# A change to a kernel

A Trainium2 kernel in Tile for eight cores. Each change is traced through the code before it is run; then its result is given, and at the end why.

## The inputs

From the reference program:

~~~python
D_MODEL = 1024
BATCH = 1
SEQ = 256
DEPTH = 2
GRID_W = 64
CTX_LEN = 256
N_MIXERS = 2
N_HYENA = (DEPTH + N_MIXERS - 1) // N_MIXERS
N_MLSTM = DEPTH // N_MIXERS
N_SUB = 3
N_MOD = 3 * N_SUB
D_FF = 2816
NORM_EPS = 1e-6
POS_BASE = 10000.0
HY_ORDER = 2
HY_SHORT = 3
HY_EMB = 33
HY_BANDS = (HY_EMB - 1) // 2
HY_FILT_HIDDEN = 64
HY_DECAY_SLOW = -math.log(1e-2) / 1.5
HY_DECAY_FAST = -math.log(1e-2) / 0.3
ML_INNER = 2 * D_MODEL
ML_HEADS = 4
ML_HEAD_DIM = ML_INNER // ML_HEADS
ML_QKV_BLOCK = 4
ML_CONV = 3
ML_CHUNK = 64
ML_NORM_EPS = 1e-5
ML_FGATE_BIAS_LO = 3.0
ML_FGATE_BIAS_HI = 6.0
kernel_name = 'hyena_mlstm_macaron_dit'
~~~

## The kernel

This version passes the check below. Parts that the changes do not touch are left out, as marked.

~~~python
import math
import numpy as np
import ml_dtypes
from concourse import mybir
import concourse.bass as bass
ACT = mybir.ActivationFunctionType
ALU = mybir.AluOpType
AX = mybir.AxisListType
ET = mybir.EngineType
BF = mybir.dt.bfloat16
F32 = mybir.dt.float32
A8 = ("core_a", "core_b", "hbm")
A4 = ("core_a", "core_b")
RG = [list(range(8))]
def input_shard_spec():
    return {
# ... lines 17 to 29 left out
        "ml_conv_b": (None, A4),
        "ml_norm_g": (None, A4),
        "ml_skip": (None, A4),
# ... lines 33 to 39 stand in the diff
    d, n = 1024, 256
    quarter = d // 4
    omega = 1.0 / (10000.0 ** (np.arange(quarter, dtype=np.float64) / quarter))
# ... lines 43 to 47 left out
    emb = np.concatenate([np.broadcast_to(re[:, None], (rows, 64, d // 2)),
                          np.broadcast_to(ce[None], (rows, 64, d // 2))], -1).reshape(n, d)
    t["pos"] = np.concatenate([emb.T, np.tile(np.eye(128), (8, 1))], 1).astype(np.float32)
    tt = np.arange(n, dtype=np.float64)
# ... lines 52 to 57 stand in the diff
    th = 2 * math.pi * np.outer(tt, f) / 512
    C = np.cos(th)
    S = np.sin(th)
    ny = (-1.0) ** tt
    SI = -S.copy()
    SI[:, 0] = ny
    dft = np.concatenate([C, SI], 1)
# ... lines 65 to 77 left out
    for half in range(2):
# ... lines 79 to 83 left out
    sel = np.zeros((32, 2, 34), np.float32)
# ... lines 85 to 90 left out
    s2 = np.zeros((2, 258), np.float32)
    s2[0, 0:128] = 1
    s2[1, 128:256] = 1
# ... lines 94 to 100 stand in the diff
    nc = tc.nc
    V, SC, PE, GP, SP = nc.vector, nc.scalar, nc.tensor, nc.gpsimd, nc.sync
    T = {k: nc.inline_tensor(v, name="tbl_" + k) for k, v in _tables().items()}
    pid = nc.partition_id(engines=[ET.SP, ET.DVE])
    head = pid // 2
    half = pid % 2
    SYNC = mybir.DependencyInfo(mybir.DependencyClass.Sync, mybir.DependencyReason.DATA)
    MS = {ET.PE, ET.SP, ET.Activation, ET.DVE}
    with tc.manual_schedule(engines=MS), tc.sbuf_pool(name="const", bufs=1) as cp, tc.sbuf_pool(name="work", bufs=2) as wk, \
# ... lines 110 to 117 stand in the diff
            return pt.tile(shape, dt, name=name, tag="tr")
        clk = {"t": 0.0, "last": None, "bytes": 0.0}
        def mm(out, lhsT, rhs, start, stop, n):
# ... lines 121 to 127 stand in the diff
            for _ in range(min(n, len(pending))):
                if pending[0][2] and pending[0][2] not in passed:
                    return
                key, fn, _ = pending.pop(0)
                clk["bytes"] += max(SIZE.get(key, 0.27), 0.1)
                d = fn()
                if inst is not None:
                    tc.add_manual_dep(d.ins, inst.ins.name, SYNC, reason="pace")
# ... lines 136 to 139 left out
        def load(key, out, in_, after=None):
            pending.append((key, lambda: dma(out, in_, SIZE.get(key, 0.27), 1.1), after))
        recent = []
        def dma(out, in_, size=0.0, limit=None):
            d = SP.dma_start(out=out, in_=in_)
            if limit:
                tot = size
                for q, n in reversed(recent):
                    tot += n
                    if tot > limit:
                        tc.add_manual_dep(d.ins, q.ins.name, SYNC, reason="depth")
                        break
            recent.append((d, size))
            return d
        cs = ct([128, 2], BF, "cs")
        ada = [ct([128, 9216], BF, "ada")] * 2
        idb = ct([128, 128], BF, "idb")
        vp = ct([67, 128], BF, "vp")
        xs = ct([128, 2, 2, 128], BF, "xs")
        posid = ct([128, 384], F32, "posid")
        posr = posid[:, 0:256]
        idf = posid[:, 256:384]
        wi = [ct([128, 2, 8, 352], BF, "wi%d" % i) for i in range(2)] * 2
        wo = [ct([128, 3, 1024], BF, "wo%d" % i) for i in range(2)] * 2
# ... lines 164 to 166 left out
        fv = ct([64, 4], BF, "fv")
        feats = ct([33, 256], F32, "feats")
# ... lines 169 to 181 stand in the diff
        msk = ct([128, 2, 256], BF, "msk")
        sel = ct([32, 2, 34], F32, "sel")
        s2 = ct([2, 258], F32, "s2")
        bgi = ct([2, 1], BF, "bgi")
        bgf = ct([34, 1], BF, "bgf")
# ... lines 187 to 199 stand in the diff
        dma(fv[:, 2:4], ins["hy_f_freq"][0].rearrange("o k -> k o"))
        dma(xs[:, 1], ins["ctx"][0].rearrange("(i p) f -> p i f", p=128))
        dma(fw2b[:], ins["hy_f_w2"][0])
# ... lines 203 to 217 left out
        for g in range(2):
            for h in range(2):
                load("wi0", *q_wi(0, g, h))
            if g == 0:
                load("fl", w3[0:64], ins["hy_f_w3"][0].rearrange("k (j n) -> k j n", n=1024)[:, :, sl])
                load("fl", w3[64:65], ins["hy_f_b3"].rearrange("o (j n) -> o j n", n=1024)[:, :, sl])
        q_wo(0)
# ... lines 225 to 231 stand in the diff
        load("vp", vp[28:31, :], ins["hy_b_in"].rearrange("o (j n) -> (o j) n", n=1024)[:, sl])
        load("vp", vp[31:34, :], ins["hy_conv_b"].rearrange("o (j n) -> (o j) n", n=1024)[:, sl])
        load("vp", vp[34:43, :], ins["hy_conv_w"].rearrange("o w (j n) -> (o w j) n", n=1024)[:, sl])
        load("vp", vp[43:55, :], ins["ml_conv_w"].rearrange("o w (t n) -> (o w t) n", n=128))
        load("vp", vp[55:59, :], ins["ml_conv_b"].rearrange("o (t n) -> (o t) n", n=128))
        load("vp", vp[59:63, :], ins["ml_norm_g"].rearrange("o (t n) -> (o t) n", n=128))
        load("vp", vp[63:67, :], ins["ml_skip"].rearrange("o (t n) -> (o t) n", n=128))
# ... lines 239 to 245 stand in the diff
        q_ffn(1)
        for j in range(9):
            load("ada1", ada[1][:, 1024 * j:1024 + 1024 * j], ins["ada_w"][1][:, 1024 * j:1024 + 1024 * j], "m0")
        q_ffn(2)
        load("mlc", bdm[:], T["bdm"][:].rearrange("p (a b) -> p a b", b=4))
        for i, nm in enumerate(("ml_w_q", "ml_w_k", "ml_w_v")):
# ... lines 252 to 258 left out
        load("mlc", bgi[:], bg[:, 0, bass.ds(head, 1)])
        load("mlc", bgf[32:34, :], bg[:, 1, bass.ds(head, 1)])
        usrc = ins["ml_w_up"][0].rearrange("(k p) n -> p k n", p=128)
# ... lines 262 to 268 stand in the diff
        mhalf = ct([128, 2], F32, "mhalf")
        V.memset(mhalf[:], -0.5)
        def xchg(stream, parts):
            outs_ = [p[0] for p in parts]
            with tc.collective(replica_groups=RG, shared_outs=outs_, sems=len(parts), stream=stream) as cc:
                incs = []
                for s, (o, i, kw) in zip(cc.sems, parts):
                    incs.append(cc.remote_dma_broadcast_einops(o, i, remote_sem=s, **kw))
                for s, inc, (o, i, kw) in zip(cc.sems, incs, parts):
                    cc.wait_inc(s, inc, acquire=[o])
        def copy_any(i, out, in_):
            if i % 2:
                return SC.copy(out=out, in_=in_)
            return V.tensor_copy(out=out, in_=in_)
# ... lines 283 to 289 stand in the diff
            return vt2[:, r:r + n]
        def ada_send(l, c0, n, key):
            need(key)
            p = mm_ps("adap")
            pv = p[:, 0:n * 16].rearrange("p (n s c) -> p n s c", s=8, c=2)
# ... lines 295 to 317 left out
        CI = {"L": 0, "C": 1}
        hs = {}
        G = {}
# ... lines 321 to 369 stand in the diff
            def gv(f, g):
# ... lines 371 to 377 stand in the diff
                M = 128 if f < 2 else 96
                pp = [pre[f], gv(f, 1)] if first else [gv(f, 0), gv(f, 1)]
# ... lines 380 to 413 stand in the diff
            fvf = ct([64, 4], F32, "fvf")
            V.tensor_copy(out=fvf[:], in_=fv[:])
# ... lines 416 to 424 left out
            for layer in range(2):
# ... lines 426 to 436 left out
                if layer == 0:
                    h1 = ct([64, 256], F32, "h1f")
                    SC.activation(h1[:], w[:], ACT.Sin)
                    cur, wgt = h1, w2f
                else:
# ... lines 442 to 449 stand in the diff
                V.tensor_tensor(out=hk[:, t].rearrange("p a n -> p (a n)"), in0=p[:], in1=hc["wins"][t][:], op=ALU.mult)
            for o in range(2):
# ... lines 452 to 454 left out
            ks = ct([128, 2, 2, 2, 128], BF, "ks")
# ... lines 456 to 493 left out
            dgh = ct([128, 3, 3, 128], BF, "dgh")
# ... lines 495 to 497 left out
            cbn = ct([128, 2], F32, "cbn")
            V.tensor_tensor(out=cbn[:], in0=vcol(31, 2), in1=nrm[:], op=ALU.mult)
# ... lines 500 to 509 stand in the diff
            rs = rstd(nm, sr)
            xp = wt([128, 3, 258], BF, "hxp" + nm)
            GP.memset(xp[:, :, 0:1], 0.0)
            GP.memset(xp[:, :, 257:258], 0.0)
            bt = wt([128, 3], F32, "hbt" + nm)
# ... lines 515 to 547 left out
            for o in range(2):
# ... lines 549 to 576 left out
                py = mm_ps("py")
# ... lines 578 to 581 left out
                zn = wt([128, 256], BF, "zn" + nm)
                V.tensor_tensor(out=zn[:], in0=a[:], in1=xo[:, o], op=ALU.mult)
                z = zn[:]
            zg = wt([128, 8, 256], BF, "rv" + nm)
            xchg(nm, [(zg[:], z, dict(repeat="R p f -> S p R f"))])
            ensure("m0c")
# ... lines 588 to 593 stand in the diff
                mm(po[:, 0:256], hwo[:, k, :], zg[:, k, :], k == 0, k == 7, 256)
            h2 = wt([128, 256], F32, "h" + nm)
# ... lines 596 to 601 stand in the diff
            for i in range(3):
                for t in range(4):
                    V.tensor_tensor(bd[:, i, t], wqr[:, i, t].unsqueeze(1).to_broadcast([128, 32, 4]), bdm[:], op=ALU.mult)
            dgm = ct([128, 4, 3, 128], BF, "dgm")
# ... lines 606 to 608 left out
            xm = ct([128, 4, 2, 258], BF, "xm", "hwi")
# ... lines 610 to 626 left out
            for hf in range(2):
                V.tensor_scalar(out=gw[:, :, :, hf, :], in0=gp[:, 0:128].rearrange("p (a di h) -> p a h di", a=8, h=4), scalar1=0.5, scalar2=None, op0=ALU.mult)
            bgif = ct([2, 1], F32, "bgif")
# ... lines 630 to 645 stand in the diff
            def up(t):
                p = ps_[t] = mm_ps("xm")
                for k in range(8):
                    mm(p[:, 0:257], wup[:, 0, k, 128 * t:128 * t + 128], ev[:, k, 0:257], k == 0, k == 7, 257)
            def evac(t):
                p = ps_[t]
                bt = wt([128, 1], F32, "mbt" + nm)
                V.tensor_copy(out=bt[:], in_=p[:, 256:257])
                t1 = wt([128, 256], BF, "t1" + nm)
                V.tensor_tensor(out=t1[:], in0=p[:, 0:256], in1=rb[:], op=ALU.mult)
                SC.activation(xm[:, t, b, 1:257], t1[:], ACT.Identity, bias=bt[:])
            def conv(t):
                q = mm_ps("mcv")
                for w in range(3):
                    mm(q[:, 0:256], dgm[:, t, w, :], xm[:, t, b, w:w + 256], w == 0, w == 2, 256)
                SC.activation(xc[:, t, 256 * b:256 * b + 256], q[:, 0:256], ACT.Silu, bias=vcol(55 + t))
            up(0)
            up(1)
            rb = ml["rb" + nm] = bcast(nm, rs)
            evac(0)
            evac(1)
            yield 0
            up(2)
            evac(2)
            conv(0)
            yield 0
            up(3)
            evac(3)
# ... lines 674 to 681 stand in the diff
                yield from gen
            ensure("m0a" if nm == "L" else "hC")
            pq = payload(nm, G["gs00"], G["m0a"][:, 0, c:c + 1])
            yield 0.9
            yield from ffn(nm, 0, *pq, lambda: (ensure("m0b"), G["g00"][:, c:c + 1])[1])
            pq = payload(nm, G["gs01"], G["m0b"][:, 1, c:c + 1])
# ... lines 688 to 690 left out
            pq = payload(nm, G["gs02"], G["m0c"][:, 1, c:c + 1])
# ... lines 692 to 700 left out
        done = set()
        def background():
# ... lines 703 to 766 left out
            yield ("at", 65.0)
            yield from ml_prep()
# ... lines 769 to 777 stand in the diff
                del gens[n], ready[n]
                return
            ready[n] = y[1] if isinstance(y, tuple) else clk["t"] + y
            pump(None, 1000)
        def ensure(ev):
            while ev not in done:
                advance("B")
        advance("B")
# ... lines 786 to 911 stand in the diff
        V.bn_aggr(out=mv[:], in_=st6[:])
        ve = ct([128, 1], F32, "ve")
# ... lines 914 to 967 stand in the diff
~~~

## The check

Each version is built for the chip and then run in the instruction-level simulator with its race detector on. The run must end, and the outputs must be finite and agree with the reference within bounds. A version can fail by a data race, a semaphore race, a deadlock, NaN or inf, wrong values, a read of memory that it has not written, or a refusal by the build. The simulator fills memory that was never written with NaN and refuses most reads of bytes that still belong to an earlier tile. Tile gives a tile its slot at its first write; tiles of one tag take their slots in the order in which the code first writes them, while other ready work may be reordered; a deadlock over slots is found when the kernel is built.

## Change 1, to the kernel above

~~~diff
--- before.py
+++ after.py
@@ -33,7 +33,7 @@
         "ml_w_q": (None, A4, None, None),
         "ml_w_k": (None, A4, None, None),
         "ml_w_v": (None, A4, None, None),
-        "ml_w_down": (None, None, A8),
+        "ml_w_down": (None, A4, None),
     }
 def _tables():
     t = {}
@@ -52,6 +52,7 @@
     tn = tt / (n - 1)
     bands = np.linspace(1e-4, 15, 16)
     ang = (2 * math.pi / n) * tt[:, None] * bands[None]
+    t["idb"] = np.eye(128)
     t["feats"] = np.ascontiguousarray(np.concatenate([tn[:, None], np.cos(ang), -np.sin(ang)], -1).T).astype(np.float32)
     t["ntn"] = np.ascontiguousarray(-tn.reshape(2, 128).T).astype(np.float32)
     f = np.arange(256, dtype=np.float64)
@@ -94,7 +95,7 @@
     s2[0, 256] = 1
     s2[1, 257] = 1
     t["s2"] = s2
-    for k in ("dft", "kdft", "idft", "bdm", "msk"):
+    for k in ("dft", "kdft", "idft", "bdm", "idb", "msk"):
         t[k] = np.ascontiguousarray(t[k]).astype(ml_dtypes.bfloat16)
     return t
 def kernel(tc, ins, outs):
@@ -110,8 +111,14 @@
             tc.psum_pool(name="ps", bufs=6) as ps, tc.psum_pool(name="pt", bufs=2) as pt:
         def ct(shape, dt, name, tag=None):
             return cp.tile(shape, dt, name=name, tag=tag or name)
+        ONE = ("ev", "rv", "sb", "zg", "hi", "hx", "fa", "fr", "fw", "ks", "wi", "ss", "sr", "pa", "pb", "pc", "pd",
+               "za", "zn", "zt", "hb", "yf", "sq", "SD", "gs", "gr", "gf", "gi", "gl", "hf", "fo")
         def wt(shape, dt, name, bufs=None, tag=None):
-            return wk.tile(shape, dt, name=name, tag=tag or name, bufs=bufs or (1 if (tag or name)[:2] in ("ev", "rv", "sb", "zg", "hi", "hx", "fa", "fr", "fw", "ks", "wi", "ss", "sr", "pa", "pb", "pc", "pd", "za", "zn", "zt", "hb", "yf", "sq") else 2))
+            if tag is None:
+                tag = name
+                if name[-1] in "PQ" and name[:-1] != "h":
+                    tag = name[:-1] + {"P": "L", "Q": "C"}[name[-1]]
+            return wk.tile(shape, dt, name=name, tag=tag, bufs=bufs or (1 if tag[:2] in ONE else 2))
         def mm_ps(name="mm"):
             return ps.tile([128, 512], F32, name=name, tag="mm")
         def tr_ps(shape, dt, name="tr"):
@@ -121,7 +128,7 @@
             clk["last"] = PE.matmul(out, lhsT, rhs, start=start, stop=stop)
             clk["t"] += max(n, 60) / 2100.0 + 0.003
         SIZE = {"wi0": 0.36, "wi1": 0.36, "wi2": 0.36, "wi3": 0.36, "fl": 0.05, "vp": 0.03, "mlc": 0.05,
-                "hwi": 0.5, "hwo": 0.5, "wdn": 1.0, "wup": 0.52}
+                "hwi": 0.5, "hwo": 0.5, "wdn": 0.27, "wup": 0.52}
         pending = []
         passed = set()
         def pump(inst, n=1):
@@ -169,13 +176,14 @@
         ntn = ct([128, 2], F32, "ntn")
         w3 = ct([65, 4, 128], BF, "w3")
         dcy = ct([128, 4, 128], BF, "dcy")
-        dft = ct([128, 2, 512], BF, "dft")
+        hyA = ct([128, 4096], BF, "hyA")
+        dft = hyA[:, 0:1024].rearrange("p (a b) -> p a b", a=2)
         kdft = ct([128, 2, 384], BF, "kdft")
-        idft = ct([128, 4, 256], BF, "idft")
+        idft = hyA[:, 1024:2048].rearrange("p (a b) -> p a b", a=4)
         hwi = ct([128, 3, 8, 128], BF, "hwi")
         hwo = ct([128, 8, 128], BF, "hwo")
         wup = ada[0][:, 0:8192].rearrange("p (a k n) -> p a k n", a=2, k=8)
-        wdn = ct([128, 16, 128], BF, "wdn")
+        wdn = hyA[:].rearrange("p (a b) -> p a b", a=4)
         bdm = ct([128, 32, 4], BF, "bdm")
         wqr = ct([128, 3, 4, 4], BF, "wqr")
         wgl = ct([128, 3, 4, 16], BF, "wgl")
@@ -187,13 +195,14 @@
         sl = bass.ds(pid * 128, 128)
         dma(cs[:, 0:1], ins["c"].rearrange("o k -> k o"))
         dma(cs[:, 1:2], ins["c_ctx"][:].unsqueeze(1))
+        dma(idb[:], T["idb"][:])
+        dma(xs[:, 0], ins["x"][0].rearrange("(i p) f -> p i f", p=128))
         dma(ada[0][:, 0:2048], ins["ada_w"][0][:, 0:2048])
+        dma(vp[18:24, :], ins["norm_g"].rearrange("l s n -> (l s) n"))
+        dma(vp[0:18, :], ins["ada_b"].rearrange("l (j n) -> (l j) n", n=1024)[:, sl])
+        dma(posid[:], T["pos"][sl, :])
         dma(dcy[:], ins["hy_log_decay"][0].rearrange("a b n -> (a b) n").unsqueeze(0).to_broadcast([128, 4, 128]))
         dma(ntn[:], T["ntn"][:])
-        dma(xs[:, 0], ins["x"][0].rearrange("(i p) f -> p i f", p=128))
-        dma(posid[:], T["pos"][sl, :])
-        dma(vp[18:24, :], ins["norm_g"].rearrange("l s n -> (l s) n"))
-        dma(vp[0:18, :], ins["ada_b"].rearrange("l (j n) -> (l j) n", n=1024)[:, sl])
         dma(fw1b[:], ins["hy_f_w1"][0])
         dma(feats[:], T["feats"][:])
         dma(fv[:, 0:1], ins["hy_f_b1"].rearrange("o k -> k o"))
@@ -225,7 +234,7 @@
         for j in range(2, 5):
             load("ada0a", ada[0][:, 1024 * j:1024 + 1024 * j], ins["ada_w"][0][:, 1024 * j:1024 + 1024 * j])
         load("kdft", kdft[:], T["kdft"][:].rearrange("p (a b) -> p a b", a=2))
-        load("dft", dft[:], T["dft"][:].rearrange("p (a b) -> p a b", a=2))
+        load("dft", dft, T["dft"][:].rearrange("p (a b) -> p a b", a=2))
         load("vp", vp[24:25, :], ins["final_g"][:].unsqueeze(0))
         load("vp", vp[25:26, :], ins["hy_b_out"][:, :])
         load("vp", vp[26:28, :], ins["hy_skip"][0])
@@ -239,7 +248,7 @@
         hsrc = ins["hy_w_in"][0].rearrange("(k p) n -> p k n", p=128)
         for j in range(3):
             load("hwi", hwi[:, j], hsrc[:, :, bass.ds(pid * 128 + 1024 * j, 128)])
-        load("idft", idft[:], T["idft"][:].rearrange("p (a b) -> p a b", a=4))
+        load("idft", idft, T["idft"][:].rearrange("p (a b) -> p a b", a=4))
         for j in range(5, 9):
             load("ada0b", ada[0][:, 1024 * j:1024 + 1024 * j], ins["ada_w"][0][:, 1024 * j:1024 + 1024 * j])
         load("hwo", hwo[:], ins["hy_w_out"][0].rearrange("(k p) n -> p k n", p=128))
@@ -262,7 +271,8 @@
         for j in range(2):
             for h in range(2):
                 load("wup", wup[:, j, 4 * h:4 * h + 4], usrc[:, 4 * h:4 * h + 4, bass.ds(head * 512 + 2048 * j, 512)], "m1")
-        load("wdn", wdn[:], ins["ml_w_down"][0].rearrange("(k p) n -> p k n", p=128))
+        for j in range(4):
+            load("wdn", wdn[:, j], ins["ml_w_down"][0][128 * j:128 * j + 128], "hyC")
         q_ffn(3)
         onesb = ct([128, 1], BF, "onesb")
         V.memset(onesb[:], 1.0)
@@ -283,7 +293,6 @@
         silc = ct([128, 2], BF, "silc")
         SC.activation(silc[:], onesb[:].to_broadcast([128, 2]), ACT.Silu)
         SC.activation(silc[:], cs[:], ACT.Silu)
-        V.tensor_copy(out=idb[:], in_=idf)
         vt = ct([128, 67], F32, "vt")
         vt2 = ct([128, 67], F32, "vt2")
         def vcol(r, n=1):
@@ -321,49 +330,55 @@
         def payload(nm, gs, shift):
             h = hs[nm]
             c = CI[nm]
-            pl = wt([128, 258], BF, "pl" + nm)
-            V.tensor_scalar(out=pl[:, 0:256], in0=h[:], scalar1=gs[:, c:c + 1], scalar2=None, op0=ALU.mult)
-            V.tensor_copy(out=pl[:, 256:258], in_=shift.to_broadcast([128, 2]))
-            sq = wt([128, 256], BF, "sq" + nm)
+            n = h.shape[1]
+            pl = wt([128, n + 2], BF, "pl" + nm)
+            V.tensor_scalar(out=pl[:, 0:n], in0=h[:], scalar1=gs[:, c:c + 1], scalar2=None, op0=ALU.mult)
+            V.tensor_copy(out=pl[:, n:n + 2], in_=shift.to_broadcast([128, 2]))
+            ev = wt([128, 8, n + 2], BF, "ev" + nm)
+            xchg(nm, [(ev[:], pl[:], dict(repeat="R p f -> S p R f"))])
+            sq = wt([128, n], BF, "sq" + nm)
             SC.activation(sq[:], h[:], ACT.Square)
-            return pl, sq
-        def send(nm, pl, sq):
+            return ev, sq
+        def send(nm, sq):
+            nt = sq.shape[1] // 128
             sp = tr_ps([128, 2], F32, "ssp")
-            for i in range(2):
+            for i in range(nt):
                 mm(sp[:, i:i + 1], sq[:, 128 * i:128 * i + 128], onesb[:], True, True, 1)
-            ss = wt([128, 2], F32, "ss" + nm)
-            V.tensor_copy(out=ss[:], in_=sp[:])
-            ev = wt([128, 8, 258], BF, "ev" + nm)
-            sr = wt([128, 8, 2], F32, "sr" + nm)
-            xchg(nm, [(ev[:], pl[:], dict(repeat="R p f -> S p R f")),
-                      (sr[:], ss[:], dict(repeat="R p i -> S p R i"))])
-            return ev, sr
+            ss = wt([128, nt], F32, "ss" + nm)
+            V.tensor_copy(out=ss[:], in_=sp[:, 0:nt])
+            sr = wt([128, 8, nt], F32, "sr" + nm)
+            xchg(nm + "s", [(sr[:], ss[:], dict(repeat="R p i -> S p R i"))])
+            return sr
         def rstd(nm, sr):
-            xx = wt([128, 2], F32, "xx" + nm)
+            nt = sr.shape[2]
+            xx = wt([128, nt], F32, "xx" + nm)
             V.tensor_reduce(out=xx[:], in_=sr[:].rearrange("p r i -> p i r"), axis=AX.X, op=ALU.add)
             V.tensor_scalar(out=xx[:], in0=xx[:], scalar1=1.0 / 1024, scalar2=1e-6, op0=ALU.mult, op1=ALU.add)
-            rs = wt([128, 2], F32, "rs" + nm)
-            GP.tensor_tensor(rs[:], xx[:], mhalf[:], op=ALU.pow)
+            rs = wt([128, nt], F32, "rs" + nm)
+            GP.tensor_tensor(rs[:], xx[:], mhalf[:, 0:nt], op=ALU.pow)
             return rs
         def bcast(nm, rs):
+            nt = rs.shape[1]
             bp = tr_ps([128, 256], F32, "bp")
-            for i in range(2):
+            for i in range(nt):
                 mm(bp[:, 128 * i:128 * i + 128], rs[:, i:i + 1].to_broadcast([128, 128]), idf, True, True, 512)
-            rb = wt([128, 256], F32, "rb" + nm)
-            SC.copy(out=rb[:], in_=bp[:])
+            rb = wt([128, 128 * nt], F32, "rb" + nm)
+            SC.copy(out=rb[:], in_=bp[:, 0:128 * nt])
             return rb
         def reduce_update(nm, rv, gate):
+            n = rv.shape[2]
             sp = mm_ps("sum")
             for r in range(8):
-                mm(sp[:, 0:256], idb[:], rv[:, r, :], r == 0, r == 7, 256)
-            h2 = wt([128, 256], F32, "h" + nm)
-            V.scalar_tensor_tensor(out=h2[:], in0=sp[:, 0:256], scalar=gate, in1=hs[nm][:], op0=ALU.mult, op1=ALU.add)
+                mm(sp[:, 0:n], idb[:], rv[:, r, :], r == 0, r == 7, n)
+            h2 = wt([128, n], F32, "h" + nm)
+            V.scalar_tensor_tensor(out=h2[:], in0=sp[:, 0:n], scalar=gate, in1=hs[nm][:], op0=ALU.mult, op1=ALU.add)
             hs[nm] = h2
-        def ffn(nm, i, pl, sq, gate):
-            ev, sr = send(nm, pl, sq)
-            yield 3.0
+        def ffn(nm, i, ev, sq, gate):
+            n = ev.shape[2] - 2
+            sr = send(nm, sq)
+            yield 2.3 if n == 256 else 1.6
             need("wi%d" % i)
-            hid = wt([128, 3, 256], BF, "hid" + nm)
+            hid = wt([128, 3, n], BF, "hid" + nm)
             rs = rstd(nm, sr)
             rb = None
             first = i == 0 and nm == "L"
@@ -371,7 +386,7 @@
                 M = 128 if f < 2 else 96
                 p = mm_ps("gv")
                 for k in range(8):
-                    mm(p[0:M, 0:257], wi[i][:, g, k, 128 * f:128 * f + M], ev[:, k, 0:257], k == 0, k == 7, 257)
+                    mm(p[0:M, 0:n + 1], wi[i][:, g, k, 128 * f:128 * f + M], ev[:, k, 0:n + 1], k == 0, k == 7, n + 1)
                 return p
             pre = [gv(f, 0) for f in range(3)] if first else None
             for f in range(3):
@@ -380,34 +395,37 @@
                 if f == 0:
                     rb = bcast(nm, rs)
                 bb = wt([128, 2], F32, "bb" + nm)
-                t1 = wt([128, 256], BF, "t1" + nm)
-                t2 = wt([128, 256], BF, "t2" + nm)
-                sg = wt([128, 256], BF, "sg" + nm)
-                V.tensor_copy(out=bb[0:M, 0:1], in_=pp[0][0:M, 256:257])
-                V.tensor_tensor(out=t1[0:M], in0=pp[0][0:M, 0:256], in1=rb[0:M], op=ALU.mult)
+                t1 = wt([128, n], BF, "t1" + nm)
+                t2 = wt([128, n], BF, "t2" + nm)
+                sg = wt([128, n], BF, "sg" + nm)
+                V.tensor_copy(out=bb[0:M, 0:1], in_=pp[0][0:M, n:n + 1])
+                V.tensor_tensor(out=t1[0:M], in0=pp[0][0:M, 0:n], in1=rb[0:M], op=ALU.mult)
                 SC.activation(sg[0:M], t1[0:M], ACT.Silu, bias=bb[0:M, 0:1])
-                V.tensor_copy(out=bb[0:M, 1:2], in_=pp[1][0:M, 256:257])
-                V.tensor_tensor(out=t2[0:M], in0=pp[1][0:M, 0:256], in1=rb[0:M], op=ALU.mult)
+                V.tensor_copy(out=bb[0:M, 1:2], in_=pp[1][0:M, n:n + 1])
+                V.tensor_tensor(out=t2[0:M], in0=pp[1][0:M, 0:n], in1=rb[0:M], op=ALU.mult)
                 V.scalar_tensor_tensor(out=hid[0:M, f, :], in0=t2[0:M], scalar=bb[0:M, 1:2], in1=sg[0:M], op0=ALU.add, op1=ALU.mult)
                 yield 0
             need("wo%d" % i)
-            sb = wt([128, 8, 256], BF, "sb" + nm)
-            ob = [mm_ps("wo") for _ in range(4)]
+            sb = wt([128, 8, n], BF, "sb" + nm)
+            per = 512 // n
+            nb = 8 // per
+            ob = [mm_ps("wo") for _ in range(nb)]
             def wmm(m, f):
                 M = 128 if f < 2 else 96
-                mm(ob[m // 2][:, 256 * (m % 2):256 * (m % 2) + 256], wo[i][0:M, f, 128 * m:128 * m + 128], hid[0:M, f, :], f == 0, f == 2, 256)
-            for b in range(4):
+                mm(ob[m // per][:, n * (m % per):n * (m % per) + n], wo[i][0:M, f, 128 * m:128 * m + 128], hid[0:M, f, :], f == 0, f == 2, n)
+            for b in range(nb):
                 for f in range(2):
-                    wmm(2 * b, f)
-            for b in range(4):
-                wmm(2 * b, 2)
-                for f in range(3):
-                    wmm(2 * b + 1, f)
-                copy_any(b, sb[:, 2 * b:2 * b + 2, :], ob[b][:].rearrange("p (a b) -> p a b", a=2))
+                    wmm(per * b, f)
+            for b in range(nb):
+                wmm(per * b, 2)
+                for j in range(1, per):
+                    for f in range(3):
+                        wmm(per * b + j, f)
+                copy_any(b, sb[:, per * b:per * b + per, :], ob[b][:].rearrange("p (a b) -> p a b", a=per))
             passed.add("%s%d" % (nm, i))
-            rv = wt([128, 8, 256], BF, "rv" + nm)
+            rv = wt([128, 8, n], BF, "rv" + nm)
             xchg(nm, [(rv[:], sb[:], dict(rearrange="R p S f -> S p R f"))])
-            yield 3.2
+            yield 3.0 if n == 256 else 2.2
             reduce_update(nm, rv, gate())
         hc = {}
         def filters():
@@ -442,8 +460,8 @@
                     SC.activation(h2a[0:64, :], w[:], ACT.Sin)
                 yield 2.5
             need("kdft")
-            hk = ct([128, 2, 4, 128], BF, "hk")
-            hsq = ct([128, 2, 4, 128], BF, "hsq")
+            hk = hyA[:, 2048:3072].rearrange("p (a b c) -> p a b c", a=2, b=4)
+            hsq = hyA[:, 3072:4096].rearrange("p (a b c) -> p a b c", a=2, b=4)
             for t in range(2):
                 p = mm_ps("flt3")
                 mm(p[:], h2a[:, 128 * t:128 * t + 128], w3[:].rearrange("k j n -> k (j n)"), True, True, 512)
@@ -500,10 +518,10 @@
             skp = ct([128, 2], F32, "skp")
             V.tensor_tensor(out=skp[:], in0=vcol(26, 2), in1=inv[:], op=ALU.mult)
             hc.update(dgh=dgh, cbn=cbn, skp=skp)
-        def hyena(nm, pl, sq):
+        def hyena(nm, ev, sq):
             c = CI[nm]
-            ev, sr = send(nm, pl, sq)
-            yield 3.0
+            sr = send(nm, sq)
+            yield 2.3
             ensure("hy")
             need("hwi")
             kf, nrm, dgh, cbn, skp = (hc[k] for k in ("kf", "nrm", "dgh", "cbn", "skp"))
@@ -588,6 +606,7 @@
             hb = wt([128, 256], F32, "hb" + nm)
             SC.activation(hb[:], hs[nm][:], ACT.Identity, bias=G["gb1"][:, c:c + 1])
             yield 2.9
+            passed.add("hy" + nm)
             need("hwo")
             po = mm_ps("hout")
             for k in range(8):
@@ -596,6 +615,11 @@
             V.scalar_tensor_tensor(out=h2[:], in0=po[:, 0:256], scalar=G["g01"][:, c:c + 1], in1=hb[:], op0=ALU.mult, op1=ALU.add)
             hs[nm] = h2
         ml = {}
+        xc = ct([128, 4, 512], BF, "xc")
+        kk = ct([128, 4, 512], BF, "kk")
+        vv = ct([128, 4, 512], BF, "vv")
+        qq = ct([128, 4, 128], BF, "qq")
+        MM = ct([2, 2, 512], F32, "MM")
         def ml_prep():
             need("mlc")
             bd = ct([128, 3, 4, 32, 4], BF, "bd")
@@ -630,16 +654,21 @@
             V.tensor_copy(out=bgif[:], in_=bgi[:])
             bgff = ct([34, 1], F32, "bgff")
             V.tensor_copy(out=bgff[32:34, :], in_=bgf[32:34, :])
-            xc = ct([128, 4, 512], BF, "xc")
-            ml.update(bdf=bdf, gw=gw, dgm=dgm, xm=xm, xc=xc, bgif=bgif, bgff=bgff)
-        def ml_stream(nm, pl, sq):
+            fc = ct([2, 512], F32, "fc", "e1")
+            gg = ct([2, 512], F32, "gg", "hwo")
+            one2 = ct([2, 256], F32, "one2", "h1f")
+            V.memset(one2[:], 1.0)
+            ml.update(fc=fc, gg=gg, one2=one2)
+            ml.update(bdf=bdf, gw=gw, dgm=dgm, xm=xm, bgif=bgif, bgff=bgff)
+        def ml_stream(nm, ev, sq):
             c = CI[nm]
             b = 1 - c
-            ev, sr = send(nm, pl, sq)
-            yield 3.0
+            sr = send(nm, sq)
+            yield 2.3
             ensure("ml")
             need("wup")
-            xm, xc, dgm = ml["xm"], ml["xc"], ml["dgm"]
+            xm, dgm, bdf = ml["xm"], ml["dgm"], ml["bdf"]
+            gwf = ml["gw"][:].rearrange("p a h f d -> p a (h f d)")
             rs = rstd(nm, sr)
             ml["ev" + nm] = ev
             ps_ = {}
@@ -674,8 +703,84 @@
             conv(1)
             yield 0
             conv(2)
-            yield 0.5
+            yield 0.7
             conv(3)
+            if nm == "L":
+                uo = ct([128, 8, 129], BF, "uo", "dgh")
+                V.tensor_copy(out=uo[:, :, 0:128], in_=ev[:, :, bass.ds(half * 128, 128)])
+                V.tensor_copy(out=uo[:, :, 128:129], in_=ev[:, :, 256:257])
+                ro = ct([128, 128], F32, "ro")
+                V.tensor_copy(out=ro[:], in_=rb[:, bass.ds(half * 128, 128)])
+            yield 0.7
+            gps = mm_ps("gates")
+            for t in range(4):
+                mm(gps[0:32, 0:256], gwf[:, t], xc[:, t, 256 * b:256 * b + 256], t == 0, False, 256)
+                mm(gps[0:32, 0:256], gwf[:, 4 + t], xm[:, t, b, 1:257], False, t == 3, 256)
+            gsn = wt([32, 256], F32, "gsn")
+            V.tensor_copy(out=gsn[:], in_=gps[0:32, 0:256])
+            grv = wt([32, 256], F32, "grv")
+            xchg("A", [(grv[:], gsn[:], dict(rearrange="R (S g) f -> S (R g) f"))])
+            if nm == "L":
+                xco = ct([128, 4, 128], BF, "xco")
+                V.tensor_copy(out=xco[:], in_=xc[:, :, bass.ds(half * 128 + 256, 128)])
+                sx = ct([128, 4, 128], BF, "sx")
+                sz = ct([128, 4, 128], BF, "sz")
+                for t in range(4):
+                    p = mm_ps("pzz")
+                    for k in range(8):
+                        mm(p[:, 0:129], wup[:, 1, k, 128 * t:128 * t + 128], uo[:, k, :], k == 0, k == 7, 129)
+                    bt = wt([128, 1], F32, "zbt")
+                    V.tensor_copy(out=bt[:], in_=p[:, 128:129])
+                    t1 = wt([128, 128], BF, "zt1")
+                    V.tensor_tensor(out=t1[:], in0=p[:, 0:128], in1=ro[:], op=ALU.mult)
+                    SC.activation(sz[:, t], t1[:], ACT.Silu, bias=bt[:])
+                pq = mm_ps("pq")
+                for t in range(4):
+                    mm(pq[:, 128 * t:128 * t + 128], bdf[:, 0, t], xco[:, t], True, True, 128)
+                SC.copy(out=qq[:].rearrange("p t n -> p (t n)"), in_=pq[:])
+            else:
+                yield 2.0
+            for t in range(4):
+                p = mm_ps("pk")
+                mm(p[:, 0:256], bdf[:, 1, t], xc[:, t, 256 * b:256 * b + 256], True, True, 256)
+                SC.copy(out=kk[:, t, 256 * b:256 * b + 256], in_=p[:, 0:256])
+            if nm == "C":
+                yield 0
+            while nm == "L" and "gC" not in done:
+                yield 0.5
+            gates(b, grv)
+            done.add("g" + nm)
+            for st in range(2):
+                p = mm_ps("pv")
+                for t in range(4):
+                    mm(p[:, 128 * t:128 * t + 128], xm[:, t, b, 1 + 128 * st:129 + 128 * st], bdf[:, 2, t], True, True, 128)
+                SC.copy(out=vv[:, 2 * b + st], in_=p[:])
+            if nm == "L":
+                for t in range(4):
+                    V.tensor_scalar(out=sx[:, t], in0=xco[:, t], scalar1=vcol(63 + t), scalar2=None, op0=ALU.mult)
+                V.tensor_tensor(out=sx[:], in0=sx[:], in1=sz[:], op=ALU.mult)
+                for t in range(4):
+                    V.tensor_scalar(out=sz[:, t], in0=sz[:, t], scalar1=vcol(59 + t), scalar2=None, op0=ALU.mult)
+                ml.update(sx=sx, sz=sz)
+        def gates(b, grv):
+            n0 = 256 * b
+            fc, gg, one2 = ml["fc"], ml["gg"], ml["one2"]
+            gt = mm_ps("gt")
+            mm(gt[0:34, 0:256], sel[:, 0], grv[:], True, False, 1024)
+            mm(gt[0:34, 0:256], sel[:, 1], grv[:, ::-1], False, True, 1024)
+            fa = wt([2, 256], F32, "gfa", tag="fa")
+            SC.activation(fa[:], gt[32:34, 0:256], ACT.Abs, bias=ml["bgff"][32:34, :])
+            SC.activation(fa[:], fa[:], ACT.Exp, scale=-1.0)
+            SC.activation(fa[:], fa[:], ACT.Ln, bias=1.0)
+            fr = wt([2, 256], F32, "gfr", tag="fr")
+            V.tensor_scalar(out=fr[:], in0=gt[32:34, 0:256], scalar1=ml["bgff"][32:34, :], scalar2=0.0, op0=ALU.add, op1=ALU.min)
+            gi = wt([2, 256], F32, "gi", tag="fr2")
+            V.tensor_scalar(out=gi[:], in0=gt[0:2, 0:256], scalar1=ml["bgif"][:], scalar2=None, op0=ALU.add)
+            lf = wt([2, 256], F32, "glf", tag="fw")
+            V.tensor_tensor(out=lf[:], in0=fr[:], in1=fa[:], op=ALU.subtract)
+            V.tensor_tensor_scan(fc[:, n0:n0 + 256], one2[:, 0:256], lf[:], fc[:, 255:256] if b else 0.0, op0=ALU.mult, op1=ALU.add)
+            V.tensor_tensor(out=gg[:, n0:n0 + 256], in0=gi[:], in1=fc[:, n0:n0 + 256], op=ALU.subtract)
+            V.tensor_tensor_scan(MM[:, 0, n0:n0 + 256], gg[:, n0:n0 + 256], gg[:, n0:n0 + 256], MM[:, 0, 255:256] if b else 0.0, op0=ALU.max, op1=ALU.max)
         def stream(nm):
             c = CI[nm]
             def run(gen):
@@ -769,9 +874,10 @@
             done.add("ml")
         gens = {"L": stream("L"), "C": stream("C"), "B": background()}
         ready = {"L": 5.9, "C": 10.0, "B": 0.0}
-        ORDER = "LCB"
+        steps = {"L": 0, "C": 0, "B": 0}
         def advance(n):
             clk["t"] = max(clk["t"], ready[n])
+            steps[n] += 1
             try:
                 y = next(gens[n])
             except StopIteration:
@@ -786,126 +892,63 @@
         clk["t"] = 5.9
         ready["B"] = 6.5
         while "L" in gens or "C" in gens:
-            cand = [n for n in ORDER if n in gens]
-            n = min(cand, key=lambda n: (max(ready[n], clk["t"]), ORDER.index(n)))
-            if n == "B" and len(cand) > 1:
-                pass
+            cand = list(gens)
+            n = min(cand, key=lambda n: (max(ready[n], clk["t"] + 0.3), n == "B", steps[n]))
             advance(n)
-        xm, xc, bdf, gw, bgif, bgff = (ml[k] for k in ("xm", "xc", "bdf", "gw", "bgif", "bgff"))
-        evL, rbL = ml["evL"], ml["rbL"]
-        kk = ct([128, 4, 512], BF, "kk")
-        vv = ct([128, 4, 512], BF, "vv")
         m1, gs12, g12 = G["m1"], G["gs12"], G["g12"]
-        gps = mm_ps("gates")
-        gwf = gw[:].rearrange("p a h f d -> p a (h f d)")
-        for t in range(4):
-            PE.matmul(gps[0:32, :], gwf[:, t], xc[:, t, :], start=(t == 0), stop=False)
-            PE.matmul(gps[0:32, :].rearrange("p (b n) -> p b n", b=2), gwf[:, 4 + t], xm[:, t, :, 1:257], start=False, stop=(t == 3))
-        gsn = ct([32, 512], F32, "gsn", "dft")
-        V.tensor_copy(out=gsn[:], in_=gps[0:32, :])
-        grv = ct([32, 512], F32, "grv", "idft")
-        xchg("A", [(grv[:], gsn[:], dict(rearrange="R (S g) f -> S (R g) f"))])
-        uo = ct([128, 8, 129], BF, "uo", "dgh")
-        V.tensor_copy(out=uo[:, :, 0:128], in_=evL[:, :, bass.ds(half * 128, 128)])
-        V.tensor_copy(out=uo[:, :, 128:129], in_=evL[:, :, 256:257])
-        ro = ct([128, 128], F32, "ro")
-        V.tensor_copy(out=ro[:], in_=rbL[:, bass.ds(half * 128, 128)])
-        xco = ct([128, 4, 128], BF, "xco")
-        V.tensor_copy(out=xco[:], in_=xc[:, :, bass.ds(half * 128 + 256, 128)])
-        qq = ct([128, 4, 128], BF, "qq")
-        pq = mm_ps("pq")
-        for t in range(4):
-            PE.matmul(pq[:, 128 * t:128 * t + 128], bdf[:, 0, t], xco[:, t], start=True, stop=True)
-        V.tensor_copy(out=qq[:].rearrange("p t n -> p (t n)"), in_=pq[:])
-        for t in range(4):
-            p = mm_ps("pk")
-            PE.matmul(p[:], bdf[:, 1, t], xc[:, t], start=True, stop=True)
-            copy_any(t + 1, kk[:, t], p[:])
-        S = mm_ps("S")
-        for t in range(4):
-            PE.matmul(S[:], qq[:, t], kk[:, t], start=(t == 0), stop=(t == 3))
-        for st in range(4):
-            p = mm_ps("pv")
-            for t in range(4):
-                PE.matmul(p[:, 128 * t:128 * t + 128], xm[:, t, st // 2, 1 + 128 * (st % 2):129 + 128 * (st % 2)], bdf[:, 2, t], start=True, stop=True)
-            copy_any(st, vv[:, st], p[:])
-        sz = ct([128, 4, 128], BF, "sz")
-        for t in range(4):
-            p = mm_ps("pzz")
-            for k in range(8):
-                PE.matmul(p[:, 0:129], wup[:, 1, k, 128 * t:128 * t + 128], uo[:, k, :], start=(k == 0), stop=(k == 7))
-            bt = wt([128, 1], F32, "zbt")
-            V.tensor_copy(out=bt[:], in_=p[:, 128:129])
-            t1 = wt([128, 128], BF, "zt1")
-            V.tensor_tensor(out=t1[:], in0=p[:, 0:128], in1=ro[:], op=ALU.mult)
-            SC.activation(sz[:, t], t1[:], ACT.Silu, bias=bt[:])
-        sx = ct([128, 4, 128], BF, "sx")
-        for t in range(4):
-            V.tensor_scalar(out=sx[:, t], in0=xco[:, t], scalar1=vcol(63 + t), scalar2=None, op0=ALU.mult)
-        gt = mm_ps("gt")
-        PE.matmul(gt[0:34, :], sel[:, 0], grv[:], start=True, stop=False)
-        PE.matmul(gt[0:34, :].rearrange("p (b n) -> p b n", b=2), sel[:, 1], grv[:].rearrange("p (b n) -> p b n", b=2)[:, :, ::-1], start=False, stop=True)
-        fr = wt([2, 512], F32, "fr_", tag="sbC")
-        V.tensor_scalar(out=fr[:], in0=gt[32:34, :], scalar1=bgff[32:34, :], scalar2=None, op0=ALU.add)
-        fa = wt([2, 512], F32, "fa_", tag="evC")
-        SC.activation(fa[:], fr[:], ACT.Abs)
-        SC.activation(fa[:], fa[:], ACT.Exp, scale=-1.0)
-        SC.activation(fa[:], fa[:], ACT.Ln, bias=1.0)
-        lf = ct([2, 512], F32, "lf", "hsq")
-        V.scalar_tensor_tensor(out=lf[:], in0=fr[:], scalar=0.0, in1=fa[:], op0=ALU.min, op1=ALU.subtract)
-        fc = ct([2, 512], F32, "fc", "hwo")
-        one2 = ct([2, 512], F32, "one2", "hk")
-        V.memset(one2[:], 1.0)
-        V.tensor_tensor_scan(fc[:], one2[:], lf[:], 0.0, op0=ALU.mult, op1=ALU.add)
-        gg = ct([2, 512], F32, "gg", "e1")
-        V.scalar_tensor_tensor(out=gg[:], in0=gt[0:2, :], scalar=bgif[:], in1=fc[:], op0=ALU.add, op1=ALU.subtract)
-        MM = wt([2, 2, 512], F32, "MM", tag="rvC")
-        V.tensor_tensor_scan(MM[:, 0], gg[:], gg[:], 0.0, op0=ALU.max, op1=ALU.max)
-        V.tensor_tensor(out=MM[:, 1], in0=MM[:, 0], in1=fc[:], op=ALU.add)
+        fc, gg = ml["fc"], ml["gg"]
+        V.tensor_tensor(out=MM[:, 1, 256:512], in0=MM[:, 0, 256:512], in1=fc[:, 256:512], op=ALU.add)
         mA = ct([2, 2, 128], F32, "mA")
         mB = ct([2, 2, 128], F32, "mB")
         V.tensor_copy(out=mA[:], in_=MM[:, :, bass.ds(half * 128 + 256, 128)])
         V.tensor_copy(out=mB[:], in_=MM[:, :, bass.ds(384 - half * 128, 128)][:, :, ::-1])
-        mj = tr_ps([128, 4], F32, "mj")
-        for a in range(2):
-            PE.matmul(mj[:, 2 * a:2 * a + 1], mA[:, a], s2[:, 256:257], start=True, stop=True)
-            PE.matmul(mj[:, 2 * a + 1:2 * a + 2], mB[:, a], s2[:, 257:258], start=True, stop=True)
-        nM = ct([128, 2], F32, "nM")
-        V.tensor_scalar(out=nM[:], in0=mj[:, 0:2], scalar1=-1.0, scalar2=None, op0=ALU.mult)
-        em = ct([128, 2], F32, "em")
-        SC.activation(em[:], mj[:, 2:4], ACT.Exp, scale=-1.0)
-        qn = ct([128, 2], F32, "qn")
-        sd = []
+        S = mm_ps("S")
+        for t in range(4):
+            mm(S[:], qq[:, t], kk[:, t], t == 0, t == 3, 512)
+        Dg = []
         for d in range(2):
             p = mm_ps("Dg")
             if d == 0:
-                PE.matmul(p[:], s2[:, 0:128], gg[:], start=True, stop=False)
+                mm(p[:], s2[:, 0:128], gg[:], True, False, 2048)
             else:
-                PE.matmul(p[:].rearrange("p (b n) -> p b n", b=2), s2[:, 128:256], gg[:].rearrange("p (b n) -> p b n", b=2)[:, :, ::-1], start=True, stop=False)
-            PE.matmul(p[:, 256:512], idb[:], msk[:, d], start=False, stop=True)
+                mm(p[:].rearrange("p (b n) -> p b n", b=2), s2[:, 128:256], gg[:].rearrange("p (b n) -> p b n", b=2)[:, :, ::-1], True, False, 2048)
+            mm(p[:, 256:512], idb[:], msk[:, d], False, True, 256)
+            Dg.append(p)
+        mj = tr_ps([128, 4], F32, "mj")
+        for a in range(2):
+            mm(mj[:, 2 * a:2 * a + 1], mA[:, a], s2[:, 256:257], True, True, 60)
+            mm(mj[:, 2 * a + 1:2 * a + 2], mB[:, a], s2[:, 257:258], True, True, 60)
+        nM = ct([128, 2], F32, "nM")
+        V.tensor_scalar(out=nM[:], in0=mj[:, 0:2], scalar1=-1.0, scalar2=None, op0=ALU.mult)
+        qn = ct([128, 2], F32, "qn")
+        em = ct([128, 2], F32, "em")
+        sd = []
+        for d in range(2):
             D = wt([128, 512], F32, "Dm", tag="win%d" % d)
-            SC.activation(D[:], p[:], ACT.Exp, bias=nM[:, d:d + 1])
-            o = wt([128, 512], F32, "SD", tag=("sbL", "rvL")[d])
+            SC.activation(D[:], Dg[d][:], ACT.Exp, bias=nM[:, d:d + 1])
+            if d == 0:
+                SC.activation(em[:], mj[:, 2:4], ACT.Exp, scale=-1.0)
+            o = wt([128, 512], BF, "SD%d" % d)
             V.scalar_tensor_tensor(out=o[:], in0=S[:], scalar=512.0 ** -0.5, in1=D[:], op0=ALU.mult, op1=ALU.mult, accum_out=qn[:, d:d + 1])
             sd.append(o)
-        aq = ct([128, 2], F32, "aq")
-        SC.activation(aq[:], qn[:], ACT.Abs)
         den = ct([128, 2], F32, "den")
-        V.tensor_tensor(out=den[:], in0=aq[:], in1=em[:], op=ALU.max)
+        V.scalar_tensor_tensor(out=den[:], in0=qn[:], scalar=-1.0, in1=qn[:], op0=ALU.mult, op1=ALU.max)
+        V.tensor_tensor(out=den[:], in0=den[:], in1=em[:], op=ALU.max)
         rf = ct([128, 2], F32, "rf")
         V.reciprocal(out=rf[:], in_=den[:])
-        pm1 = ct([128, 512], F32, "pm1", "kf0")
-        V.tensor_scalar(out=pm1[:], in0=sd[0][:], scalar1=rf[:, 0:1], scalar2=None, op0=ALU.mult)
-        pm = ct([128, 512], BF, "pm")
-        V.scalar_tensor_tensor(out=pm[:], in0=sd[1][:], scalar=rf[:, 1:2], in1=pm1[:], op0=ALU.mult, op1=ALU.add)
-        tp = tr_ps([128, 4, 128], BF, "pmt")
+        dg = ct([128, 2, 128], BF, "dg")
+        for d in range(2):
+            V.tensor_scalar(out=dg[:, d], in0=idb[:], scalar1=rf[:, d:d + 1], scalar2=None, op0=ALU.mult)
+        tp = mm_ps("pmt")
         for st in range(4):
-            PE.transpose(tp[:, st], pm[:, 128 * st:128 * st + 128], idb[:])
+            for d in range(2):
+                mm(tp[:, 128 * st:128 * st + 128], sd[d][:, 128 * st:128 * st + 128], dg[:, d], d == 0, d == 1, 128)
         pT = ct([128, 4, 128], BF, "pT")
-        V.tensor_copy(out=pT[:], in_=tp[:])
+        V.tensor_copy(out=pT[:, 0:2], in_=tp[:, 0:256].rearrange("p (a b) -> p a b", a=2))
+        SC.copy(out=pT[:, 2:4], in_=tp[:, 256:512].rearrange("p (a b) -> p a b", a=2))
         ph = mm_ps("ph")
         for st in range(4):
-            PE.matmul(ph[:], pT[:, st], vv[:, st], start=(st == 0), stop=(st == 3))
+            mm(ph[:], pT[:, st], vv[:, st], st == 0, st == 3, 512)
         st6 = ct([128, 6], F32, "st6")
         V.bn_stats(out=st6[:], in_=ph[:])
         mv = ct([128, 2], F32, "mv")
@@ -914,54 +957,64 @@
         V.tensor_scalar(out=ve[:], in0=mv[:, 1:2], scalar1=1e-5, scalar2=None, op0=ALU.add)
         rv_ = ct([128, 1], F32, "rv_")
         GP.tensor_tensor(rv_[:], ve[:], mhalf[:, 0:1], op=ALU.pow)
+        nmr = ct([128, 1], F32, "nmr")
+        V.scalar_tensor_tensor(out=nmr[:], in0=mv[:, 0:1], scalar=-1.0, in1=rv_[:], op0=ALU.mult, op1=ALU.mult)
         hn = ct([128, 512], BF, "hn")
-        V.tensor_scalar(out=hn[:], in0=ph[:], scalar1=mv[:, 0:1], scalar2=rv_[:], op0=ALU.subtract, op1=ALU.mult)
-        tp2 = tr_ps([128, 4, 128], BF, "hnt")
-        for t in range(4):
-            PE.transpose(tp2[:, t], hn[:, 128 * t:128 * t + 128], idb[:])
+        V.tensor_scalar(out=hn[:, 0:256], in0=ph[:, 0:256], scalar1=mv[:, 0:1], scalar2=rv_[:], op0=ALU.subtract, op1=ALU.mult)
+        SC.activation(hn[:, 256:512], ph[:, 256:512], ACT.Identity, bias=nmr[:], scale=rv_[:])
         ya = ct([128, 4, 128], BF, "ya")
-        for t in range(4):
-            V.scalar_tensor_tensor(out=ya[:, t], in0=tp2[:, t], scalar=vcol(59 + t), in1=sx[:, t], op0=ALU.mult, op1=ALU.add)
         yb = ct([128, 4, 128], BF, "yb")
-        V.tensor_tensor(out=yb[:], in0=ya[:], in1=sz[:], op=ALU.mult)
-        yg = wi[0][:].rearrange("p a k n -> p (a k n)")[:, 0:4096].rearrange("p (r t f) -> p r t f", r=8, t=4)
-        xchg("L", [(yg, yb[:], dict(repeat="R p t f -> S p R t f"))])
+        for h2 in range(2):
+            tp2 = tr_ps([128, 2, 128], BF, "hnt")
+            for t in range(2):
+                PE.transpose(tp2[:, t], hn[:, 256 * h2 + 128 * t:256 * h2 + 128 * t + 128], idb[:])
+            V.tensor_tensor(out=ya[:, 2 * h2:2 * h2 + 2], in0=tp2[:], in1=ml["sz"][:, 2 * h2:2 * h2 + 2], op=ALU.mult)
+            V.tensor_tensor(out=yb[:, 2 * h2:2 * h2 + 2], in0=ya[:, 2 * h2:2 * h2 + 2], in1=ml["sx"][:, 2 * h2:2 * h2 + 2], op=ALU.add)
         need("wdn")
-        pdn = mm_ps("pdn")
-        for h_ in range(4):
-            for t in range(4):
-                PE.matmul(pdn[:, 0:256].rearrange("p (a b) -> p a b", a=2), wdn[:, 4 * h_ + t, :], yg[:, 2 * h_:2 * h_ + 2, t, :], start=(h_ == 0 and t == 0), stop=(h_ == 3 and t == 3))
-        h2 = wt([128, 256], F32, "hL")
-        V.scalar_tensor_tensor(out=h2[:], in0=pdn[:, 0:256], scalar=m1[:, 5, 0:1], in1=hs["L"][:], op0=ALU.mult, op1=ALU.add)
-        hs["L"] = h2
-        pq = payload("L", gs12, m1[:, 6, 0:1])
-        for _ in ffn("L", 3, *pq, lambda: g12[:, 0:1]):
-            pass
-        h = hs["L"]
-        hf = ct([128, 256], BF, "hf")
-        V.tensor_scalar(out=hf[:], in0=h[:], scalar1=vcol(24), scalar2=None, op0=ALU.mult)
-        sq = ct([128, 256], BF, "sqf")
-        SC.activation(sq[:], h[:], ACT.Square)
-        sp = tr_ps([128, 2], F32, "spf")
-        for i in range(2):
-            PE.matmul(sp[:, i:i + 1], sq[:, 128 * i:128 * i + 128], onesb[:], start=True, stop=True)
-        ssf = ct([128, 2], F32, "ssf")
-        V.tensor_copy(out=ssf[:], in_=sp[:])
-        tp3 = tr_ps([128, 2, 128], BF, "fot")
-        for i in range(2):
-            PE.transpose(tp3[:, i], hf[:, 128 * i:128 * i + 128], idb[:])
-        fo = ct([128, 2, 128], BF, "fo")
-        SC.copy(out=fo[:], in_=tp3[:])
-        fg = wt([128, 8, 2, 128], BF, "fg", tag="evC")
-        sg2 = ct([128, 8, 2], F32, "sg2")
-        xchg("L", [(fg[:], fo[:], dict(repeat="R p i f -> S p R i f")),
-                   (sg2[:], ssf[:], dict(repeat="R p i -> S p R i"))])
-        xr = ct([128, 2], F32, "xr")
-        V.tensor_reduce(out=xr[:], in_=sg2[:].rearrange("p r i -> p i r"), axis=AX.X, op=ALU.add)
-        V.tensor_scalar(out=xr[:], in0=xr[:], scalar1=1.0 / 1024, scalar2=1e-6, op0=ALU.mult, op1=ALU.add)
-        rr = ct([128, 2], F32, "rr")
-        GP.tensor_tensor(rr[:], xr[:], mhalf[:], op=ALU.pow)
-        for i in range(2):
-            oo = wt([128, 8, 128], BF, "oo", tag=("sbL", "rvL")[i])
-            V.tensor_scalar(out=oo[:], in0=fg[:, :, i, :], scalar1=rr[:, i:i + 1], scalar2=None, op0=ALU.mult)
-            (SP if i == 0 else SC).dma_start(out=outs[0][0, 128 * i:128 * i + 128, :], in_=oo[:].rearrange("p r f -> p (r f)"))
+        ysb = wt([128, 8, 128], BF, "sbL")
+        for g in range(2):
+            p = mm_ps("pdn")
+            for m in range(4):
+                for t in range(4):
+                    mm(p[:, 128 * m:128 * m + 128], wdn[:, t, 512 * g + 128 * m:512 * g + 128 * m + 128], yb[:, t], t == 0, t == 3, 128)
+            copy_any(g, ysb[:, 4 * g:4 * g + 4], p[:].rearrange("p (a b) -> p a b", a=4))
+        yrv = wt([128, 8, 128], BF, "rvL")
+        xchg("A", [(yrv[:], ysb[:], dict(rearrange="R p S f -> S p R f"))])
+        CI.update({"P": 0, "Q": 0})
+        def last_half(nm, i):
+            po = mm_ps("pdo")
+            for hd in range(4):
+                mm(po[:, 0:128], idb[:], yrv[:, 2 * hd + i], hd == 0, hd == 3, 128)
+            h = wt([128, 128], F32, "h" + nm)
+            V.scalar_tensor_tensor(out=h[:], in0=po[:, 0:128], scalar=m1[:, 5, 0:1], in1=hs["L"][:, 128 * i:128 * i + 128], op0=ALU.mult, op1=ALU.add)
+            hs[nm] = h
+            pq = payload(nm, gs12, m1[:, 6, 0:1])
+            yield 0.8
+            yield from ffn(nm, 3, *pq, lambda: g12[:, 0:1])
+            h = hs[nm]
+            hf = wt([128, 128], BF, "hf" + nm)
+            V.tensor_scalar(out=hf[:], in0=h[:], scalar1=vcol(24), scalar2=None, op0=ALU.mult)
+            sq = wt([128, 128], BF, "sq" + nm)
+            SC.activation(sq[:], h[:], ACT.Square)
+            yield 0.4
+            tp3 = tr_ps([128, 128], BF, "fot")
+            PE.transpose(tp3[:], hf[:], idb[:])
+            fo = wt([128, 128], BF, "fo" + nm)
+            V.tensor_copy(out=fo[:], in_=tp3[:])
+            fg = wt([128, 8, 128], BF, "rv" + nm)
+            xchg(nm, [(fg[:], fo[:], dict(repeat="R p f -> S p R f"))])
+            sr = send(nm, sq)
+            yield 2.5
+            rr = rstd(nm, sr)
+            oo = wt([128, 8, 128], BF, "sb" + nm)
+            V.tensor_scalar(out=oo[:, 0:4], in0=fg[:, 0:4], scalar1=rr[:], scalar2=None, op0=ALU.mult)
+            SC.activation(oo[:, 4:8], fg[:, 4:8], ACT.Copy, scale=rr[:])
+            for g in range(2):
+                SP.dma_start(out=outs[0][0, 128 * i:128 * i + 128, 512 * g:512 * g + 512], in_=oo[:, 4 * g:4 * g + 4].rearrange("p r f -> p (r f)"))
+        gens.clear()
+        gens.update({"P": last_half("P", 0), "Q": last_half("Q", 1)})
+        ready = {"P": clk["t"], "Q": clk["t"]}
+        steps = {"P": 0, "Q": 0}
+        while gens:
+            n = min(gens, key=lambda n: (max(ready[n], clk["t"] + 0.3), steps[n]))
+            advance(n)
~~~

### Trace

1. Hunks in order.
 - `ml_w_down` is sharded on its rows, and an `idb` table joins the bf16 list.
 - `wt` gets the `ONE` list plus a map from names ending P/Q to tags ending L/C.
 - `wdn` is sized 0.27. `hyA` [128,4096] bf16 holds dft, idft, hk, hsq and later wdn. The start DMAs are reordered, and wdn is loaded in four pieces after "hyC".
 - `payload` now sends `ev` itself, while `send` moves only the sums on stream `nm + "s"`. `rstd`, `bcast`, `reduce_update` and `ffn` take width n.
 - `hyena` and `ml_stream` take the new arguments. gates, k, v, q and z move into `ml_stream`, and `gates(b, grv)` is new. fc, gg and one2 take tags e1, hwo and h1f.
 - The scheduler breaks ties by `steps`. The tail is rewritten with two half streams P and Q.

2. `idb`. `np.eye(128)` is cast to bf16 and DMA'd into the [128,128] tile before the first use. The removed `V.tensor_copy(out=idb[:], in_=idf)` was its only other printed writer. `idf` is still loaded by the `posid` DMA. Sound.

3. `wdn` shape. 2048 rows over four give 512 per core. `ins["ml_w_down"][0][128 * j:128 * j + 128]` is [128,1024], and `wdn[:, j]` of `a=4` is [128,1024]. For group g=1, m=3 the columns run 512+384 to 1024, inside the row. Holds.

4. `hyA` overlap. Elements 0:1024 dft, 1024:2048 idft, 2048:3072 hk, 3072:4096 hsq; wdn covers all 4096. Can wdn land before the last hyena read? The load waits for `passed.add("hyC")`, and it also queues behind `wup`, which is gated by "m1". L starts at 5.9 against 10.0 for C, so its hyena is written earlier. All views belong to one tile, so overlapping accesses are ordered. No fault shows.

5. `ffn` at n=128: per = 4, nb = 2. Does a `start` wipe an open group in the bank? For b=0, `wmm(0,0)` and `wmm(0,1)` run, later `wmm(0,2)` closes group 0, then j=1..3 each run three matmuls. The Trainium skill's PSUM page says `first_mm` clears the whole bank's bits, yet each neighbour is finished by then and its data stays. At n=256, per = 2 gives the old order. The "pmt" and "pdn" groups are also consecutive and complete one by one.

6. Values. `dg` is diag(rf), so sd^T times dg gives the transposed, scaled sum. `tp2` times g·sz plus skip·xc·sz equals the old product. `max(-qn, qn)` is the absolute value. The scans chain through columns 255, with b=0 (C) first. `MM[:, 1, 256:512]` is written before mA and mB read only columns 256 to 512. Numerically consistent.

7. Tail tags. evP maps to evL, rvQ to rvC, and hP stays its own tag. `yrv` sits in rvL and is read in the first step of both P and Q. P yields 0.8 after its first step, so Q takes its first step before P writes `rv` again. No cycle there.

8. `gates` temporaries use fa, fr, fr2 and fw with one slot each. C's call ends before L's begins, and each tile's last reader is inside the call. Closed.

9. `gsn` and `grv`. `wt([32, 256], F32, "grv")` has tag "grv", whose first two letters are in `ONE` ("gr"), so there is one slot for both streams. "gs" gives gsn one slot as well. The old code had one grv for both halves. Which stream writes first, and where is each tile last read? `grv` is filled by `xchg("A", ...)` and read only by `gates(b, grv)`. L's `gates` sits behind `while nm == "L" and "gC" not in done: yield 0.5`, and "gC" is added after C's `gates`. So on PE the gate matmuls always come C, then L.

10. Suppose C's exchange is written first. C's grv takes the slot, C's gate matmuls read it, and L's grv then takes it. No cycle in this order.

11. Suppose L's exchange is written first. L's grv takes the slot. C's grv needs it released, which needs L's `sel` matmuls to have read it. Those stand behind C's `sel` matmuls on PE, because L's generator writes none of them until "gC" is in `done`. C's `sel` matmuls wait for C's grv. The cycle is C's grv → L's gate matmul → C's gate matmul → C's grv. gsn is harmless, since L's is released when its send has finished.

12. Which order does the emitter produce? The key is `(max(ready[n], clk["t"] + 0.3), n == "B", steps[n])` over `cand = list(gens)`, in order L, C, B. L starts at 5.9, C at 10.0. The printed yields before `xchg("A")` are the same for both streams: 2.3 in `ml_stream`, then zeros, 0.7, 0.7; `ffn` and `hyena` likewise. The `yield 2.0` for C and the L loop come after the exchange. When both are past their ready times the one with fewer steps goes, so C can catch up to equality; at equality L is first in the list. When neither is, the earlier ready time wins, and L reached that yield earlier. Nothing printed lets C pass L at the same step.

13. Trip: at equal steps, both at the second 0.7, L resumes, writes gps, gsn and grv, and calls `xchg("A")`. It goes straight on to z, q and k, then loops with 0.5 while "gC" is missing. C resumes, writes its gps and gsn, then asks for grv, which is step 11's case. The loop itself shows that L is expected there before C's gates. Parts of `stream` are left out and could hold L back; that cannot be told from the page.

14. `uo` in tag "dgh" and `gg` in tag "hwo" need the hyena reads of both streams written earlier. Two streams staying near step parity put C's hyena well before L's `conv(3)`. They close on that lag.

15. Weighing. The arithmetic, bank use and new views hold. The one firm suspicion is the single grv slot with acquisition L then C and reading C then L, a circular wait that the build would find. It depends on L writing first, which the printed key favours and the omitted stream lines could reverse. A deadlock over slots is the expected first failure.

Verdict before the run: it deadlocks (chance of passing: 36 in 100).

### Result

The version deadlocked.

~~~text
concourse.bass_interp.DeadlockException: Deadlock detected!
Tile grv_2338 (needed by I-2339, InstRemoteDMABroadcastHostgenTriggerAnt from kernel.py::283) is waiting for a slot of tag 'grv' (without tag= or offset=, a tile's tag is its name) of pool 'work' (bufs=1); all of that tag's slots are held by grv_2244.
If the tiles on a line above must be live at the same time, raise bufs= for their tag or give some of them another tag.
Core 0, ins I-2341, InstRemoteDMABroadcastHostgenTriggerAnt from kernel.py::286 deadlocked waiting for instruction I-2339, InstRemoteDMABroadcastHostgenTriggerAnt from kernel.py::283 to complete in instruction I-2341
Core 0, ins I-2342, InstRemoteWaitInc from kernel.py::288 deadlocked waiting for instruction I-2341, InstRemoteDMABroadcastHostgenTriggerAnt from kernel.py::286 to complete in instruction I-2342
Core 0, ins I-2342, InstRemoteWaitInc from kernel.py::288 deadlocked waiting for instruction I-2339, InstRemoteDMABroadcastHostgenTriggerAnt from kernel.py::283 to start in instruction I-2342
Core 0, ins I-2356, InstMatmult from kernel.py::128 deadlocked waiting for instruction I-2342, InstRemoteWaitInc from kernel.py::288 to complete in instruction I-2356
Core 0, ins I-2357, InstMatmult from kernel.py::128 deadlocked waiting for instruction I-2342, InstRemoteWaitInc from kernel.py::288 to complete in instruction I-2357
Core 0, ins I-2357, InstMatmult from kernel.py::128 deadlocked waiting for instruction I-2356, InstMatmult from kernel.py::128 to start in instruction I-2357
Core 0, ins I-2359, InstActivation from kernel.py::772 deadlocked waiting for instruction I-2357, InstMatmult from kernel.py::128 to complete in instruction I-2359
Core 0, ins I-2360, InstActivation from kernel.py::773 deadlocked waiting for instruction I-2359, InstActivation from kernel.py::772 to complete in instruction I-2360
[cut]
~~~

## Why change 1 failed

Another version passed the same check. Against the failing version:

~~~diff
--- before.py
+++ after.py
@@ -716,9 +716,9 @@
             for t in range(4):
                 mm(gps[0:32, 0:256], gwf[:, t], xc[:, t, 256 * b:256 * b + 256], t == 0, False, 256)
                 mm(gps[0:32, 0:256], gwf[:, 4 + t], xm[:, t, b, 1:257], False, t == 3, 256)
-            gsn = wt([32, 256], F32, "gsn")
+            gsn = wt([32, 256], F32, "gsn" + nm, tag="yf" + nm)
             V.tensor_copy(out=gsn[:], in_=gps[0:32, 0:256])
-            grv = wt([32, 256], F32, "grv")
+            grv = wt([32, 256], F32, "grv" + nm, tag="hb" + nm)
             xchg("A", [(grv[:], gsn[:], dict(rearrange="R (S g) f -> S (R g) f"))])
             if nm == "L":
                 xco = ct([128, 4, 128], BF, "xco")
~~~

The one slot of tag `grv` closes a circular wait. `wt([32, 256], F32, "grv")` passes no tag, so the tag is the name, the same for both streams; "gr" is in `ONE`, so `bufs` is 1. The message confirms it: `grv_2338` waits for a slot of tag 'grv' (bufs=1), held by `grv_2244`.

Each call of `ml_stream` fills its own `grv` by `xchg("A", ...)`, and only `gates(b, grv)` reads it. The code holds L's call back with `while nm == "L" and "gC" not in done`, and "gC" is added after C's `gates`. Counted from the hunk header, lines 772 and 773 of the message are the `ACT.Abs` and `ACT.Exp` of `gates`, so I-2356 and I-2357 are the two `sel` matmuls of the call that lacks the slot. That call is C's: had C filled its `grv` first, its `sel` matmuls would have read it without waiting for L, and the slot would have come free, as step 10 says. L therefore owns `grv_2244`, which is freed only after L's `sel` matmuls, and on PE those stand behind C's. `cc.wait_inc` itself holds no engine; C's matmuls wait because they read `grv`, the buffer named in `acquire=[o]`, and its exchange cannot proceed while I-2339, from the `with tc.collective` line, lacks the slot.

The rule has two halves: by the check's text a tile takes its slot at its first write, and, as the slot held by `grv_2244` shows, it keeps the slot until its readers are done. The repair's `tag="hb" + nm` gives each stream its own slot, which removes the cycle, a cure. `gsn` with `tag="yf" + nm` was not in the wait named.

On a chip. The build stops while the instructions are being ordered, so no program exists and nothing reaches a chip.

The trace in hindsight. The forecast was right. Step 11 decided it: L takes the slot, C reads first. Step 12 ends with "Nothing printed lets C pass L at the same step", which is true of the printed lines only; the unseen lines of `stream` left the order open, as steps 13 and 15 say. The message settles it: the second `grv` starves and the `sel` matmuls of its call wait for it, which only the order of step 11, L first, produces. Recounted: "gs" and "gr" are both in `ONE`, one slot each, as step 9 says; per = 4 and nb = 2 at n=128 hold. Step 14 closes on a likely lag, not on a line; the passing version keeps those tags.

To carry over. When work done once moves into generators that run as two streams, check each one-slot tag they share: where `tc.manual_schedule` keeps the reading engine in written order, the order in which the streams first write it must match the order in which a flag or queue lets them read it.
